# A change to a kernel

A Trainium2 kernel in raw Bass. Each change is traced through the code before it is run; then its result is given, and at the end why.

## The inputs

From the reference program:

~~~python
D_MODEL = 1024
BATCH = 1
SEQ = 256
DEPTH = 1
N_META = 16
N_HEADS = 16
N_KV_HEADS = 4
HEAD_DIM = 64
Q_PER_KV = N_HEADS // N_KV_HEADS
Q_DIM = N_HEADS * HEAD_DIM
KV_DIM = N_KV_HEADS * HEAD_DIM
WINDOW = 128
ATT_BLOCK = 128
N_BUCKETS = 32
MAX_DISTANCE = 128
SSM_EXPAND = 2
D_INNER = SSM_EXPAND * D_MODEL
SSM_HEAD_DIM = 64
N_SSM_HEADS = D_INNER // SSM_HEAD_DIM
N_GROUPS = 4
HEADS_PER_GROUP = N_SSM_HEADS // N_GROUPS
D_STATE = 128
CONV_WIDTH = 4
CONV_DIM = D_INNER + 2 * N_GROUPS * D_STATE
CHUNK = 128
DT_MIN = 0.001
DT_MAX = 0.1
N_EXPERTS = 32
TOP_K = 4
D_FF = D_MODEL
SWIGLU_ALPHA = 1.702
SWIGLU_LIMIT = 7.0
MOE_BLOCK = 256
N_BRANCHES = 2
EPS = 1e-5
IN_SIZES = (Q_DIM, KV_DIM, KV_DIM, D_INNER, CONV_DIM, N_SSM_HEADS, N_BRANCHES * D_MODEL)
IN_DIM = sum(IN_SIZES)
kernel_name = "hybrid_swa_ssd_moe_block"
_drawn_inputs = setup_inputs
def setup_inputs(seed: int = 0) -> dict:
    key = jax.random.key(seed)
    ks = jax.random.split(key, 24)
    def nrm(k, shape, scale):
        return jax.random.normal(k, shape, jnp.float32) * scale
    def gain(k, shape):
        return 1.0 + nrm(k, shape, 0.02)
    dt0 = jnp.exp(jax.random.uniform(ks[8], (DEPTH, N_SSM_HEADS), jnp.float32)
                  * (math.log(DT_MAX) - math.log(DT_MIN)) + math.log(DT_MIN))
    return {
        "x": nrm(ks[0], (BATCH, SEQ, D_MODEL), 1.0),
        "meta_tokens": nrm(ks[1], (N_META, D_MODEL), 1.0),
        "rel_bias": nrm(ks[2], (N_BUCKETS, N_HEADS), 0.5),
        "norm_mix_g": gain(ks[3], (DEPTH, D_MODEL)),
        "w_in": nrm(ks[4], (DEPTH, D_MODEL, IN_DIM), D_MODEL ** -0.5),
        "attn_sinks": nrm(ks[5], (DEPTH, N_HEADS), 0.5),
        "conv_w": nrm(ks[6], (DEPTH, CONV_WIDTH, CONV_DIM), CONV_WIDTH ** -0.5),
        "conv_b": nrm(ks[7], (DEPTH, CONV_DIM), 0.01),
        "dt_bias": dt0 + jnp.log(-jnp.expm1(-dt0)),
        "a_log": jnp.log(jax.random.uniform(ks[9], (DEPTH, N_SSM_HEADS), jnp.float32, 1.0, 16.0)),
        "d_skip": gain(ks[10], (DEPTH, N_SSM_HEADS)),
        "ssm_norm_g": gain(ks[11], (DEPTH, D_INNER)),
        "w_attn_br": nrm(ks[12], (DEPTH, Q_DIM, D_MODEL), Q_DIM ** -0.5),
        "w_ssm_br": nrm(ks[13], (DEPTH, D_INNER, D_MODEL), D_INNER ** -0.5),
        "w_out": nrm(ks[14], (DEPTH, D_MODEL, D_MODEL), D_MODEL ** -0.5),
        "norm_ffn_g": gain(ks[15], (DEPTH, D_MODEL)),
        "w_router": nrm(ks[16], (DEPTH, D_MODEL, N_EXPERTS), D_MODEL ** -0.5),
        "b_router": nrm(ks[17], (DEPTH, N_EXPERTS), 0.01),
        "w_exp_in": nrm(ks[18], (DEPTH, N_EXPERTS, D_MODEL, 2 * D_FF), D_MODEL ** -0.5),
        "b_exp_in": nrm(ks[19], (DEPTH, N_EXPERTS, 2 * D_FF), 0.01),
        "w_exp_out": nrm(ks[20], (DEPTH, N_EXPERTS, D_FF, D_MODEL), D_FF ** -0.5),
        "b_exp_out": nrm(ks[21], (DEPTH, N_EXPERTS, D_MODEL), 0.01),
        "norm_final_g": gain(ks[22], (D_MODEL,)),
    }
def setup_inputs(seed=0):
    import zlib
    import numpy as np
    out = dict(_drawn_inputs(seed))
    spreads = {}
    factors = {'attn_sinks': 8.0, 'b_exp_in': 8.0, 'b_exp_out': 8.0, 'norm_final_g': 2.83}
    for name, (base, spread) in spreads.items():
        noise = np.random.default_rng([zlib.crc32(name.encode()), seed]).standard_normal(out[name].shape)
        drawn = base * np.exp(spread * noise) if base else spread * noise
        out[name] = jnp.asarray(drawn.astype(out[name].dtype))
    for name, factor in factors.items():
        out[name] = (out[name] * factor).astype(out[name].dtype)
    return out
~~~

## The kernel

This version passes the check below. Parts that the changes do not touch are left out, as marked.

~~~python
import math
from contextlib import ExitStack
import numpy as np
import concourse.bass as bass
from concourse import mybir
F32 = mybir.dt.float32
BF16 = mybir.dt.bfloat16
U32 = mybir.dt.uint32
I32 = mybir.dt.int32
ALU = mybir.AluOpType
ACT = mybir.ActivationFunctionType
AX = mybir.AxisListType.X
P = 128
D = 1024
KT = D // P
META = 16
SEQ = 256
NT = META + SEQ
BLK = 128
HEADS, KV, HD = 16, 4, 64
NB, MAXD, WINDOW = 32, 128, 128
# ... lines 22 to 31 left out
EPS = 1e-5
ALPHA, LIMIT = 1.702, 7.0
COL_Q, COL_K, COL_V, COL_Z = 0, 1024, 1280, 1536
# ... lines 35 to 41 left out
FSLOTS = 7
# ... lines 43 to 45 left out
VL = 400
# ... lines 47 to 60 left out
class Chain:
    def __init__(self, eng, sem, base=0):
        self.eng, self.sem, self.base, self.n = eng, sem, base, 0
    def link(self, ins):
        self.n += 1
        ins.then_inc(self.sem, 1)
        self.eng.wait_ge(self.sem, self.base + self.n)
def hybrid_layer(nc, x, meta, rel, g_mix, w_in, sinks, conv_w, conv_b, dt_bias, a_log, d_skip, g_ssm,
                 w_att, w_ssm, w_out, g_ffn, w_rt, b_rt, w1, b1, w2, b2, g_fin, c_sq, c_oh, out):
    ctx = ExitStack()
    with ctx:
        def sb(name, shape, dt=F32):
            return ctx.enter_context(nc.sbuf_tensor(name, shape, dt))
        def sem(name):
            return ctx.enter_context(nc.semaphore(name))
        ring = sb("ring", [P, SLOTS, SLOT])
        squares = sb("squares", [P, 5, P])
        ident, tri_le, tri_gt, ones, iota2 = (squares[:, i, :] for i in range(5))
# ... lines 79 to 81 left out
        cols = sb("cols", [P, 152])
        col_cw, col_cb = cols[:, 0:96], cols[:, 96:120]
        col_gmix, col_gffn, col_gssm = cols[:, 120:128], cols[:, 128:136], cols[:, 136:152]
        dtb, alog, dskip, brt = (sb(n, [P, 32]) for n in ("dtb", "alog", "dskip", "brt"))
        sink_nat, sink_p = sb("sink_nat", [P, HEADS]), sb("sink_p", [P, HEADS])
        half_neg = sb("half_neg", [P, 8])
        ssq, rstd = sb("ssq", [P, 8]), sb("rstd", [P, 8])
        dts = sb("dts", [P, 7, 96])
# ... lines 90 to 92 left out
        tab = sb("tab", [NB + 1, 2, HEADS])
# ... lines 94 to 105 left out
        uT = at(0, KT, NT)
# ... lines 107 to 110 left out
        R = 11520
        qT = at(R, KT, SEQ)
        kT = at(R + 2048, KV // 2, NT)
        vTC = at(R + 3136, 3, KV * HD)
        toep = at(R + 3904, HEADS, LK)
        xin = at(R + 3904, 3, D)
        dtT = at(6400, NT)
        logit = at(R + 10560, 2, 2, LK)
        ohs = at(R + 10560, 2, VL)
        avec = at(R + 11360, 2, VL)
        pT = at(R + 12224, 2, 640)
# ... lines 122 to 146 left out
        upart = at(R + 10240, 3, 2, D, dt=BF16)
# ... lines 148 to 153 left out
        s2 = at(5760, SEQ)
        gwt = at(6016, 2, P)
        usel = at(R + 4096, KT, CAP)
# ... lines 157 to 162 stand in the diff
        wtok = at(SM + 176, 2, 40)
        ident3 = at(SM + 256, 40)
        ofl = at(SM + 296, 8)
# ... lines 166 to 175 left out
        gfin, fin = odd_bufs[0][:, 0:D], odd_bufs[0][:, D:3 * D].rearrange("p (c d) -> p c d", c=2)
        bank = [ctx.enter_context(nc.psum_tensor(f"bank{i}", [P, 512], F32)) for i in range(8)]
        bias_rows = nc.dram_tensor("bias_rows", (HEADS, 2, VL), F32, kind="Internal").ap()
        slot_loaded = [sem(f"slot_loaded{i}") for i in range(SLOTS)]
# ... lines 180 to 186 stand in the diff
        zeros_set, sq_done, ssq_ready, rstd_ready, un_ready, acc_final, tail_chain = (sem(n) for n in (
            "zeros_set", "sq_done", "ssq_ready", "rstd_ready", "un_ready", "acc_final", "tail_chain"))
        tile_ready, tile_saved = sem("tile_ready"), sem("tile_saved")
        rows_T, cols_saved, tab_ready, avec_ready, avec_saved = (sem(n) for n in (
            "rows_T", "cols_saved", "tab_ready", "avec_ready", "avec_saved"))
        a_ready, cum_ready, decay_ready, alog_exp, nabs_ready, dt_exp = (sem(n) for n in (
            "a_ready", "cum_ready", "decay_ready", "alog_exp", "nabs_ready", "dt_exp"))
        qk_ready, logit_done, max_ready, exp_ready, p_ready, pt_ready, ptm_saved, ptb_saved, pv_ready, ya_saved = (
            sem(n) for n in ("qk_ready", "logit_done", "max_ready", "exp_ready", "p_ready", "pt_ready",
                             "ptm_saved", "ptb_saved", "pv_ready", "ya_saved"))
        conv_ready, csig_ready, xs_ready, tr_ready, tr_saved, xdec0_ready, st0_ready, st0_saved, z_ready, z_saved = (
            sem(n) for n in ("conv_ready", "csig_ready", "xs_ready", "tr_ready", "tr_saved", "xdec0_ready",
                             "st0_ready", "st0_saved", "z_ready", "z_saved"))
        au_ready, seg_ready, e_ready, m_ready, y_ready, y_done, yn_ready = (sem(n) for n in (
            "au_ready", "seg_ready", "e_ready", "m_ready", "y_ready", "y_done", "yn_ready"))
        gate_ready, gate_saved, branch_used, gsig_ready, m_done, h_ready, h_done = (sem(n) for n in (
            "gate_ready", "gate_saved", "branch_used", "gsig_ready", "m_done", "h_ready", "h_done"))
        u2_ready, u2_saved, lg_ready, b2_cleared, topexp_in, topexp_ready, mask_ready, rank_ready, up_done, resid_done = (
            sem(n) for n in ("u2_ready", "u2_saved", "lg_ready", "b2_cleared", "topexp_in", "topexp_ready", "mask_ready", "rank_ready", "up_done", "resid_done",
                             ))
        b1_ready, flag_ready, hid_ready = sem("b1_ready"), sem("flag_ready"), sem("hid_ready")
        g_ready, gat_ready, s2_ready, s2_saved, usel_ready, glu_ready, esig_ready, hs_ready, hT_ready, hT_saved = (
            sem(n) for n in ("g_ready", "gat_ready", "s2_ready", "s2_saved", "usel_ready", "glu_ready",
                             "esig_ready", "hs_ready", "hT_ready", "hT_saved"))
        b_ready, gw_ready, ye_saved, last_sc_ready, fin_ready = (sem(n) for n in (
            "b_ready", "gw_ready", "ye_saved", "last_sc_ready", "fin_ready"))
        def cols_of(w, c0, kt=KT, k0=0, n=256):
            return w[k0 * P:(k0 + kt) * P, c0:c0 + n].rearrange("(k p) c -> p k c", p=P)
        def slot_view(s, *shape):
            names = "abc"[:len(shape)]
            return ring[:, s, 0:int(np.prod(shape))].rearrange(
                f"p ({' '.join(names)}) -> p {' '.join(names)}", **{names[i]: shape[i] for i in range(len(shape))})
        chunks = []
        def add(*parts):
# ... lines 221 to 238 stand in the diff
        cz = [[add((lambda s: slot_view(s, 4, 512), cols_of(w_in, COL_Z + 512 * n, kt=4, k0=4 * h, n=512)))
               for h in range(2)] for n in range(4)]
        w_att_v = w_att.rearrange("(j h r d) c -> h j d r c", j=2, h=2, r=4)
        def att_branch_chunk(dp):
            parts = []
            for half in range(2):
                for j in range(2):
                    parts.append((lambda s, half=half, j=j: slot_view(s, KT, 256)[64 * half:64 * half + 64, 4 * j:4 * j + 4, :],
                                  w_att_v[half, j, :, :, 256 * dp:256 * dp + 256]))
            return add(*parts)
        ca = [att_branch_chunk(dp) for dp in range(2)]
        cs = []
        for dp in range(4):
            if dp >= 2:
                ca.append(att_branch_chunk(dp))
            cs.append([add((K8, cols_of(w_ssm, 256 * dp, k0=k0))) for k0 in (0, 8)])
        co = [add((lambda s: slot_view(s, 2, 1024), cols_of(w_out, 0, kt=2, k0=2 * i, n=1024))) for i in range(4)]
        FRONT = len(chunks)
        loaded_at, seen = [], [0] * SLOTS
        for n, parts in enumerate(chunks):
            seen[n % FSLOTS] += 16 * len(parts)
# ... lines 260 to 269 stand in the diff
        def branch_chunk(j):
            dp, bi = branch_order[j]
            return (ca[dp], *cs[dp])[bi]
# ... lines 273 to 281 stand in the diff
            for n in pair:
                released[n] = (z_ready, 2 * i + 2)
        for dp in range(4):
            for n in cg[dp]:
                released[n] = (gate_ready, 2 * dp + 2)
            for bi, n in enumerate((ca[dp], *cs[dp])):
                released[n] = (branch_used, branch_order.index((dp, bi)) + 1)
        for n in co:
            released[n] = (h_ready, 2)
# ... lines 291 to 310 left out
            src += [w2_v[ahead:][one, h].rearrange("e p f -> p (e f)") for h in range(2)]
            return src
        G_PASS, EXP = E + 2, E + 1
# ... lines 314 to 322 stand in the diff
                    dst = dst.rearrange("p (c f) -> p c f", c=2)
                sp.dma_start(dst, src).then_inc(loaded, 16)
            sources = expert_sources(0), expert_sources(1)
            for n, parts in enumerate(chunks):
                if n == ca[0] + FSLOTS + 1:
                    sp.wait_ge(y_done, 8)
                    for i in range(2):
                        fetch(i, sources[0][i], 0)
                if n == co[0]:
                    sp.wait_ge(tile_ready, T_END)
                    fetch(2, sources[0][2], 0)
                if n >= FSLOTS:
                    sp.wait_ge(*released[n - FSLOTS])
                for dst, src in parts:
                    sp.dma_start(dst(n % FSLOTS), src).then_inc(slot_loaded[n % FSLOTS], 16)
            def first_experts():
                sp.wait_ge(branch_used, 12)
                fetch(3, sources[0][3], 0)
                fetch(4, sources[0][4], 0)
                sp.wait_ge(m_done, 8)
                fetch(5, sources[0][5], 0)
                sp.wait_ge(h_ready, 2)
                for i in range(3):
                    fetch(i, sources[1][i], 1)
                sp.wait_ge(lg_ready, 1)
                fetch(3, sources[1][3], 1)
            def doubled(sources, odd, used):
                for i in DOUBLED:
                    sp.wait_ge(slot_used, used + (i + 1))
                    fetch(i, sources[i], odd)
            def single(sources, odd, used):
                for i in range(DOUBLED.stop, PARTS):
                    sp.wait_ge(slot_used, used + (i + 1))
# ... lines 356 to 372 left out
            sp.wait_ge(flag_ready, 1)
            more = sp.value_load(ofl[0:1, 0:1].bitcast(I32), min_val=0, max_val=1)
            with sp.If(more):
# ... lines 376 to 383 left out
                sp.wait_ge(slot_used, PASSES * E * PARTS - PARTS + 1)
            sp.wait_ge(slot_used, E * PARTS - PARTS + 1)
            sp.dma_start(gfin, bass.AP(g_fin.tensor, 0, [[0, P], [1, D]])).then_inc(gfin_in, 16)
            for c in range(2):
                sp.wait_ge(fin_ready, c + 1)
                sp.dma_start(out[c * P:(c + 1) * P, :], fin[:, c, :]).then_inc(out_done, 16)
# ... lines 390 to 404 stand in the diff
            pool.dma_start(wdt[:, :, :], cols_of(w_in, COL_DT, n=SH)).then_inc(vec_in, 16)
            pool.dma_start(wrt[:, :, :].rearrange("p (s k) e -> p s k e", k=2), w_rt.rearrange("(s p k) e -> p s k e", p=P, k=2)).then_inc(vec_in, 16)
# ... lines 407 to 413 stand in the diff
                pool.dma_start(toep[:, :, 0:META], toeplitz(0, 0, META)).then_inc(toep_in, 16)
                pool.dma_start(toep[:, :, META:NT], toeplitz(META, 1, SEQ)).then_inc(toep_in, 16)
                pool.dma_start(toep[:, :, NT:NT + META], toeplitz(BLK, 0, META)).then_inc(toep_in, 16)
                pool.dma_start(toep[:, :, NT + META:LK], toeplitz(BLK + META, 1, BLK)).then_inc(toep_in, 16)
            for n in range(1, 7):
                rsqrt(n)
                if n == 2:
                    pool.wait_ge(y_done, 8)
                    pool.dma_start(xres, x.rearrange("(c p) d -> p c d", p=P)).then_inc(xres_in, 16)
                    pool.wait_ge(tile_ready, T_END)
# ... lines 424 to 431 left out
                    for half in range(2):
                        pool.dma_start(ysb[CAP * half:CAP * half + E, :], b2[:, 512 * half:512 * half + 512]).then_inc(b2_in, 16)
        @block.scalar
# ... lines 435 to 461 stand in the diff
            def tile(p):
                act.wait_ge(tile_ready, p + 1)
# ... lines 464 to 474 stand in the diff
                if i == 4:
                    saved(sc.activation(dtT[0:SH, :], tile(T_DT)[0:SH, 0:NT], ACT.Copy))
                saved(sc.activation(qT[:, i, ::-1], tile(T_Q[i])[:, 0:SEQ], ACT.Copy))
                if i == 4:
                    b = tile(T_DTT)
                    ch.link(sc.activation(dts[0:META, 2, 0:SH], b[0:META, 0:SH], ACT.Copy))
                    saved(sc.activation(dts[:, 2, SH:3 * SH], b[:, SH:3 * SH], ACT.Copy))
            act.wait_ge(vec_in, 7 * 16)
            sc.activation(dts[:, 6, 0:SH], alog[:, :], ACT.Exp).then_inc(alog_exp, 1)
            act.wait_ge(nabs_ready, 1)
            sc.activation(dts[:, 4, :], dts[:, 3, :], ACT.Exp).then_inc(dt_exp, 1)
# ... lines 486 to 504 left out
            def att_save_y(t):
                act.wait_ge(pv_ready, t + 1)
                sc.activation(yaT[:, t, :].rearrange("p (c q) -> p c q", c=2)[:, :, ::-1],
                              bank[7][:, 0:SEQ].rearrange("p (c q) -> p c q", c=2), ACT.Copy).then_inc(ya_saved, 1)
            def gate_save(d):
                act.wait_ge(gate_ready, d + 1)
                sc.activation(gsig[:, d, :], bank[2 + d % 2][:, :], ACT.Copy).then_inc(gate_saved, 1)
# ... lines 512 to 531 left out
            def conv_tr(i):
# ... lines 533 to 537 left out
                if i < 4:
                    ch.link(sc.activation(bTC[0:META, 0, i * P:(i + 1) * P], b[0:META, 0:P], ACT.Copy))
                    sc.activation(bTC[:, 1, i * P:(i + 1) * P], b[:, P:2 * P], ACT.Copy).then_inc(tr_saved, 1)
                else:
# ... lines 542 to 545 left out
                    sc.activation(xTC[:, :, j * P:(j + 1) * P],
                                  b[:, P:3 * P].rearrange("p (c n) -> p c n", c=2), ACT.Copy).then_inc(tr_saved, 1)
            def st0_save(g):
                act.wait_ge(st0_ready, g + 1)
                sc.activation(hst[:, g, :], bank[6][:, :], ACT.Copy).then_inc(st0_saved, 1)
            def z_evict(it):
# ... lines 552 to 556 left out
                sc.activation(ztmp[:, it % 2, :], z_bank(it)[:, :], ACT.Copy).then_inc(z_saved, 1)
# ... lines 558 to 590 left out
            for i in range(16):
                act.wait_ge(tile_ready, T_Y + i + 1)
                saved(sc.activation(yT[:, i, :], bank[4 + i % 4][:, 0:SEQ], ACT.Copy,
                                    scale=col_gssm[:, i:i + 1]))
# ... lines 595 to 613 left out
            def s2_save(n):
                act.wait_ge(s2_ready, n + 1)
                sc.activation(s2, bank[6][:, 0:SEQ], ACT.Copy).then_inc(s2_saved, 1)
            def expert(t):
                for half in range(2):
                    act.wait_ge(glu_ready, t * 2 + half + 1)
                    sc.activation(sig[:, half, :], glu[:, half, :], ACT.Sigmoid, scale=ALPHA).then_inc(esig_ready, 1)
                s2_save(t + 1)
                for half in range(2):
                    act.wait_ge(hT_ready, t * 2 + half + 1)
                    sc.activation(hT[:, half, :, :], bank[4 + half][:, 0:256].rearrange("p (b n) -> p b n", b=2),
                                  ACT.Copy).then_inc(hT_saved, 1)
                act.wait_ge(slot_used, t * PARTS + PARTS)
                sc.activation(ysb, bank[6][:, :], ACT.Copy).then_inc(ye_saved, 1)
            act.wait_ge(s2_ready, 1)
            sc.activation(s2[:, 0:P], bank[6][:, 0:P], ACT.Copy).then_inc(ye_saved, 1)
            sc.activation(s2[:, P:SEQ], bank[6][:, P:SEQ], ACT.Copy).then_inc(s2_saved, 1)
# ... lines 631 to 637 left out
            for i in range(4):
                act.wait_ge(last_sc_ready, i + 1)
                squared(sc.activation(glu.rearrange("p a b -> p (a b)"), bank[i][:, :], ACT.Square,
                                      accum_out=ssq[:, i:i + 1]), 13 + i + 1)
        @block.vector
        def _(dve):
            v = nc.vector
            ch = Chain(dve, dve_chain)
            def done(ins, s, val):
# ... lines 647 to 665 stand in the diff
            raw, nabs, ex, tt, acc1 = (dts[:, i, :] for i in (2, 3, 4, 5, 1))
            c3 = (lambda v_: v_.rearrange("p (c h) -> p c h", c=3))
            bc = (lambda v_: v_.unsqueeze(1).to_broadcast([P, 3, SH]))
            dve.wait_ge(tile_saved, T_DTT + 1)
            ch.link(v.tensor_tensor(c3(raw), c3(raw), bc(dtb[:, :]), ALU.add))
            ch.link(v.tensor_scalar(tt, raw, -1.0, None, ALU.mult))
            done(v.tensor_tensor(nabs, raw, tt, ALU.min), nabs_ready, 1)
            ch.link(v.tensor_scalar(raw, raw, 0.0, None, ALU.max))
            dve.wait_ge(dt_exp, 1)
            ch.link(v.tensor_scalar(tt, ex, 2.0, None, ALU.add))
# ... lines 676 to 735 left out
            def conv(i):
                ct = conv_tiles[i]
                w = (lambda k: col_cw[:, k * 24 + ct:k * 24 + ct + 1])
                dve.wait_ge(tile_saved, T_X + i + 1)
# ... lines 740 to 798 left out
            def group_scale(half):
                dve.wait_ge(sq_done, 3 + 4 * (half + 1))
                m = ssq[:, 4 * half:4 * half + 4]
                done(v.tensor_scalar(m, m, float(G) / DI, EPS, ALU.mult, ALU.add), ssq_ready, 2 + half)
            def group_norm(half):
                dve.wait_ge(rstd_ready, 2 + half)
# ... lines 805 to 844 left out
            for d in range(8):
# ... lines 846 to 854 left out
                done(v.tensor_tensor(mT[:, d, :], gmul[:, d % 2, 0:256], gmul[:, d % 2, 256:512], ALU.add), m_done, d + 1)
            dve.wait_ge(xres_in, 16)
            for c in range(2):
                dve.wait_ge(h_ready, c + 1)
                for n in range(2):
                    done(v.tensor_tensor(acc[:, c, 512 * n:512 * n + 512], bank[2 * c + n][:, :],
                                         xres[:, c, 512 * n:512 * n + 512], ALU.add), h_done, 2 * c + n + 1)
                dve.wait_ge(sq_done, 12 + c)
                done(v.tensor_scalar(ssq[:, c:c + 1], ssq[:, c:c + 1], 1.0 / D, EPS, ALU.mult, ALU.add), ssq_ready, 4 + c)
                dve.wait_ge(rstd_ready, 4 + c)
                dve.wait_ge(b1_spread, 32)
                done(v.tensor_scalar(un[:, c, :].rearrange("p (s k q) -> p s q k", s=4, k=2),
                                     acc[:, c, :].rearrange("p (s q k) -> p s q k", s=4, k=2),
                                     rstd[:, c:c + 1], None, ALU.mult), un_ready, 4 + c)
                ch.link(v.tensor_copy(upart[:, 0, c, :], un[:, c, :]))
                dve.wait_ge(resid_done, c + 1)
                ch.link(v.tensor_tensor(ures[:, c, :], un[:, c, :], upart[:, 0, c, :], ALU.subtract))
                ch.link(v.tensor_copy(upart[:, 1, c, :], ures[:, c, :]))
                ch.link(v.tensor_tensor(ures[:, c, :], ures[:, c, :], upart[:, 1, c, :], ALU.subtract))
                done(v.tensor_copy(upart[:, 2, c, :], ures[:, c, :]), up_done, c + 1)
            ch.link(v.tensor_tensor(tri_lt_b, tri_le, ident, ALU.subtract))
# ... lines 876 to 879 left out
            for i in range(3):
                ch.link(v.tensor_copy(ident3[E * i:E * i + E, 0:E], ident[E * i:E * i + E, E * i:E * i + E]))
# ... lines 882 to 921 left out
            def usel_save(n):
                dve.wait_ge(gat_ready, n + 1)
                v.tensor_tensor(usel, bank[7][:, :].rearrange("p (k s) -> p k s", k=KT),
                                col_gffn.unsqueeze(2).to_broadcast([P, KT, CAP]), ALU.mult).then_inc(usel_ready, 1)
# ... lines 926 to 979 left out
            for c in range(2):
                dve.wait_ge(sq_done, 13 + 2 * c + 2)
                tail.link(v.tensor_tensor(ssq[:, 4 + c:5 + c], ssq[:, 2 * c:2 * c + 1], ssq[:, 2 * c + 1:2 * c + 2], ALU.add))
                done(v.tensor_scalar(ssq[:, 4 + c:5 + c], ssq[:, 4 + c:5 + c], 1.0 / D, EPS, ALU.mult, ALU.add), ssq_ready, 6 + c)
                dve.wait_ge(rstd_ready, 6 + c)
                for n in range(2):
                    ins = v.scalar_tensor_tensor(fin[:, c, 512 * n:512 * n + 512], bank[2 * c + n][:, :], rstd[:, 4 + c:5 + c],
                                                 gfin[:, 512 * n:512 * n + 512], ALU.mult, ALU.mult)
                ins.then_inc(fin_ready, 1)
        @block.tensor
        def _(pe):
# ... lines 991 to 997 stand in the diff
            for k in range(2):
                ins = tn.transpose(bank[4][:, 160 + 4 * k:164 + 4 * k], gffn4[0:4, k::2], ident[0:4, 0:4])
            ins.then_inc(rows_T, 1)
            pe.wait_ge(tab_ready, 1)
            mm(bank[5][0:HEADS, 0:VL], tab[0:NB + 1, 1, :], ohs[0:NB + 1, 0, :], True, True)
            mm(bank[6][0:HEADS, 0:VL], tab[0:NB + 1, 1, :], ohs[0:NB + 1, 1, :], True, True).then_inc(avec_ready, 1)
            def tile(p):
                if p >= 4:
                    pe.wait_ge(tile_saved, p - 3)
                return bank[p % 4]
# ... lines 1008 to 1035 stand in the diff
                    b = tile(T_DT)
                    pe.wait_ge(vec_in, 7 * 16)
# ... lines 1038 to 1047 stand in the diff
                    for c, (t0, t1) in enumerate(spans):
                        ins = tn.transpose(b[0:t1 - t0, SH * c:SH * c + SH], dtT[0:SH, t0:t1], ident[0:SH, 0:SH])
                    ready(ins)
            pe.wait_ge(avec_saved, 1)
            pe.wait_ge(tile_saved, T_X)
            def att_qk(t):
                if t >= 1:
                    pe.wait_ge(logit_done, 2 * t)
                for queries, k1, c0 in ((slice(0, BLK), NT, 0), (slice(BLK, SEQ), META + BLK, NT)):
# ... lines 1057 to 1085 left out
            def gate_half(h):
# ... lines 1087 to 1090 left out
                arrived(pe, n)
                wg = slot_view(n % FSLOTS, KT, 256)
                for k in range(KT):
                    ins = mm(bank[2 + d % 2][:, 256 * gi:256 * gi + 256], wg[:, k, P * (d % 2):P * (d % 2) + P],
                             uT[:, k, META:NT], k == 0, k == KT - 1)
                if gi:
                    ins.then_inc(gate_ready, 1)
            att_qk(0)
# ... lines 1099 to 1104 stand in the diff
            ins.then_inc(cum_ready, 1)
            pe.wait_ge(decay_ready, 1)
            for _ in range(GATE_FIRST - 4):
# ... lines 1108 to 1131 left out
            def state0(g):
# ... lines 1133 to 1135 left out
                mm(bank[6][:, :], bTC[:, 0, P * g:P * g + P], xdec0, True, True).then_inc(st0_ready, 1)
            def z_tile(it):
                g, c = divmod(it, 2)
                t0 = META + BLK * c
# ... lines 1140 to 1148 left out
            def ssd_seg(it):
                g, c = divmod(it, 2)
                t0 = META + BLK * c
# ... lines 1152 to 1155 left out
                mm(cb_bank(it)[:, 0:BLK], bT[:, g, t0:t0 + BLK], cT[:, g, t0:t0 + BLK], True, True)
                for j in range(2):
                    ins = mm(bank[j][:, :], tri_gt, au[:, it % 2, 4 * j:4 * j + 4, :], True, True)
                ins.then_inc(seg_ready, 1)
            for i in range(24 + 5):
# ... lines 1161 to 1167 stand in the diff
                if i == 2:
                    pe.wait_ge(ya_saved, 8)
                    pe.wait_ge(zeros_set, 2)
                if 0 <= i - 2 < 24:
                    conv_transposes(i - 2)
                if i == 25:
                    pe.wait_ge(tile_saved, T_Y)
# ... lines 1175 to 1177 left out
            def ssd_y(it):
                g, c = divmod(it, 2)
                t0 = META + BLK * c
# ... lines 1181 to 1199 left out
            def branch(j, halves=(0, 1)):
# ... lines 1201 to 1203 left out
                c0 = 0 if bi == 0 else 256
# ... lines 1205 to 1216 left out
            for i in range(16):
                pe.wait_ge(yn_ready, 4 if i < 8 else 8)
                if i >= 4:
                    pe.wait_ge(tile_saved, T_Y + i - 3)
                b = bank[4 + i % 4]
                for c in range(2):
                    ins = tn.transpose(b[:, P * c:P * c + P], zy[:, c, P * i:P * i + P], ident)
                ready(ins)
                if i in (3, 7):
                    branch(1, (i // 4,))
            for j in range(2, 12):
                if branch_order[j][1]:
                    pe.wait_ge(tile_saved, T_Y + 8 * branch_order[j][1])
                branch(j)
            def ffn_transposes(c):
                pe.wait_ge(un_ready, 4 + c)
                for k in range(KT):
                    ins = tn.transpose(bank[4 + 2 * c + k // 4][:, P * (k % 4):P * (k % 4) + P], un[:, c, P * k:P * k + P], ident)
                    if k % 4 == 3:
                        ins.then_inc(u2_ready, 1)
            def router(c):
                for k in range(KT):
                    if k % 4 == 0:
                        pe.wait_ge(u2_saved, 2 * c + k // 4 + 1)
                    ins = mm(bank[4][:, E * c:E * c + E], u2T[:, k, P * c:P * c + P], wrt[:, k, :], k == 0, k == KT - 1)
# ... lines 1242 to 1272 left out
            mm(bank[5][:, 2 * E:3 * E], ones_b, maskb[:, 1, :], False, True).then_inc(rank_ready, 1)
# ... lines 1274 to 1353 left out
            for c in range(2):
                for half in range(2):
                    r = slice(CAP * half, CAP * half + CAP)
                    mm(bank[2 * c + half][:, :], s2[r, P * c:P * c + P], ysb[r, :], False, True).then_inc(last_sc_ready, 1)
def kernel(**inputs):
# ... lines 1359 to 1371 left out
    squares = np.stack([i[:, None] == i[None, :], i[:, None] <= i[None, :], i[:, None] > i[None, :],
# ... lines 1373 to 1385 left out
~~~

## The check

Each version is built for the chip and then run in the instruction-level simulator with its race detector on. The run must end, and the outputs must be finite and agree with the reference within bounds. A version can fail by a data race, a semaphore race, a deadlock, NaN or inf, wrong values, a read of memory that it has not written, or a refusal by the build. The simulator fills memory that was never written with NaN and refuses most reads of bytes that still belong to an earlier tile.

## Change 1, to the kernel above

~~~diff
--- before.py
+++ after.py
@@ -157,6 +157,7 @@
         hT = at(R + 4608, 2, 2, P)
         lin = hsw = at(R + 5120, 2, 256)
         SM = R + 13312
+        xT_bank = [0, 1, 2, 3, 7, 4, 2, 3]
         gsel = at(SM, 2, CAP, dt=BF16)
         bsel = at(SM + 64, CAP, dt=BF16)
         pos = at(SM + 96, 2, 40)
@@ -180,7 +181,10 @@
         slot_used = sem("slot_used")
         even_loaded = [sem(f"even_loaded{i}") for i in range(PARTS)]
         odd_loaded = [sem(f"odd_loaded{i}") for i in DOUBLED]
-        x_in, const_in, vec_in, row_in, rel_in = (sem(n) for n in ("x_in", "const_in", "vec_in", "row_in", "rel_in"))
+        const_in, vec_in, row_in, rel_in = (sem(n) for n in ("const_in", "vec_in", "row_in", "rel_in"))
+        x_in, ident_in = [sem(f"x_in{c}") for c in range(3)], sem("ident_in")
+        xT_ready, uT_even, uT_odd, pads_set, last_ssq, last_rstd, meta_ready = (sem(n) for n in (
+            "xT_ready", "uT_even", "uT_odd", "pads_set", "last_ssq", "last_rstd", "meta_ready"))
         toep_out, toep_in, xres_in, b1_in, b1_spread, b2_in, gfin_in, out_done = (sem(n) for n in (
             "toep_out", "toep_in", "xres_in", "b1_in", "b1_spread", "b2_in", "gfin_in", "out_done"))
         dve_chain, act_chain = sem("dve_chain"), sem("act_chain")
@@ -221,18 +225,9 @@
             chunks.append(parts)
             return len(chunks) - 1
         K8 = (lambda s: slot_view(s, KT, 256))
-        ck = add((K8, cols_of(w_in, COL_K)))
-        cvv = add((K8, cols_of(w_in, COL_V)))
-        cq = []
-        for j in range(2):
-            for r in range(0, 4, 2):
-                parts = []
-                for half in range(2):
-                    c0 = COL_Q + (8 * j + 4 * half + r) * HD
-                    for i in range(2):
-                        parts.append((lambda s, half=half, i=i: slot_view(s, KT, 2, 128)[:, :, i, HD * half:HD * half + HD],
-                                      cols_of(w_in, c0 + HD * i, n=HD)))
-                cq.append(add(*parts))
+        K4 = (lambda s: slot_view(s, 4, 512))
+        ckv = [add((K4, cols_of(w_in, COL_K, kt=4, k0=4 * h, n=512))) for h in range(2)]
+        cq = [[add((K4, cols_of(w_in, COL_Q + 512 * j, kt=4, k0=4 * h, n=512))) for h in range(2)] for j in range(2)]
         cg = [[add((K8, cols_of(w_in, COL_G + D * gi + 256 * dp))) for gi in range(2)] for dp in range(4)]
         conv_tiles = [16 + i for i in range(8)] + list(range(16))
         cx = [add((K8, cols_of(w_in, COL_X + conv_tiles[2 * i] * P))) for i in range(12)]
@@ -260,10 +255,10 @@
             loaded_at.append(seen[n % FSLOTS])
         def arrived(eng, n):
             eng.wait_ge(slot_loaded[n % FSLOTS], loaded_at[n])
-        T_U, T_K, T_V = 0, 8, 10
-        T_DT, T_DTT = 17, 19
-        T_Q = [13, 14, 15, 16, 18, 20, 21, 22]
-        T_X = 23
+        T_K, T_V = 0, 2
+        T_DT, T_DTT = 9, 11
+        T_Q = [5, 6, 7, 8, 10, 12, 13, 14]
+        T_X = 15
         T_Y = T_X + 24
         T_END = T_Y + 16
         branch_order = [(0, 0), (1, 0), (0, 1), (0, 2), (1, 1), (1, 2)] + [(dp, bi) for dp in (2, 3) for bi in range(3)]
@@ -273,9 +268,10 @@
         def branch_done(dp):
             return branch_order.index((dp, 2)) + 1
         released = [None] * FRONT
-        released[ck], released[cvv] = (tile_ready, T_K + 2), (tile_ready, T_V + 3)
-        for i, n in enumerate(cq):
-            released[n] = (tile_ready, T_Q[2 * i + 1] + 1)
+        for h in range(2):
+            released[ckv[h]] = (tile_ready, T_V + 3)
+            for j in range(2):
+                released[cq[j][h]] = (tile_ready, T_Q[4 * j + 3] + 1)
         for i, n in enumerate(cx):
             released[n] = (tile_ready, T_X + 2 * i + 2)
         for i, pair in enumerate(cz):
@@ -314,9 +310,11 @@
         block = ctx.enter_context(nc.Block())
         @block.sync
         def _(sp):
-            sp.dma_start(xin[:, 1:3, :], x.rearrange("(c p) d -> p c d", p=P)).then_inc(x_in, 16)
-            sp.dma_start(xin[0:META, 0, :], meta).then_inc(x_in, 16)
-            sp.wait_ge(row_in, 5 * 16)
+            sp.dma_start(xin[0:META, 0, :], meta).then_inc(x_in[0], 16)
+            for c in range(2):
+                sp.dma_start(xin[:, c + 1, :], x[c * P:(c + 1) * P, :]).then_inc(x_in[c + 1], 16)
+            sp.dma_start(tab[0:NB, 0, :], rel).then_inc(rel_in, 16)
+            sp.dma_start(ohs[0:NB + 1, :, :], c_oh).then_inc(rel_in, 16)
             def fetch(i, src, odd):
                 dst, loaded = expert_buf(i, odd)
                 if i >= 4:
@@ -390,15 +388,15 @@
             sp.wait_ge(out_done, 32)
         @block.gpsimd
         def _(pool):
-            pool.dma_start(ohs[0:NB + 1, :, :], c_oh).then_inc(rel_in, 16)
-            pool.dma_start(tab[0:NB, 0, :], rel).then_inc(rel_in, 16)
-            norms = ((0, 3), (0, 4), (4, 8), (0, 1), (1, 2), (4, 5), (5, 6))
+            norms = ((0, 2), (0, 4), (4, 8), (0, 1), (1, 2), (4, 5), (5, 6))
             def rsqrt(n):
                 pool.wait_ge(ssq_ready, n + 1)
                 a, b = norms[n]
                 pool.tensor_tensor(rstd[:, a:b], ssq[:, a:b], half_neg[:, a:b],
                                    ALU.pow).then_inc(rstd_ready, 1)
             rsqrt(0)
+            pool.wait_ge(last_ssq, 1)
+            pool.tensor_tensor(rstd[:, 2:3], ssq[:, 2:3], half_neg[:, 2:3], ALU.pow).then_inc(last_rstd, 1)
             for dst, src, n in ((dtb, dt_bias, SH), (alog, a_log, SH), (dskip, d_skip, SH), (brt, b_rt, E),
                                 (sink_nat, sinks, HEADS)):
                 pool.dma_start(dst[:, :], bass.AP(src.tensor, 0, [[0, P], [1, n]])).then_inc(vec_in, 16)
@@ -407,7 +405,7 @@
             pool.wait_ge(avec_saved, 1)
             pool.dma_start(bias_rows, avec[0:HEADS, :, :]).then_inc(toep_out, 16)
             pool.wait_ge(toep_out, 16)
-            pool.wait_ge(tile_ready, T_U + 8)
+            pool.wait_ge(xT_ready, 8)
             def toeplitz(x0, half, n):
                 return bass.AP(bias_rows.tensor, half * VL + x0, [[1, P], [2 * VL, HEADS], [1, n]])
             with nc.allow_non_contiguous_dma(reason="short runs of the bias"):
@@ -435,27 +433,33 @@
         def _(act):
             sc = nc.scalar
             ch = Chain(act, act_chain)
-            act.dma_start(squares[:, :, :], c_sq).then_inc(const_in, 16)
+            act.dma_start(ident, c_sq[:, 0, :]).then_inc(ident_in, 16)
             act.dma_start(rows[0:96, 0, :], conv_w.rearrange("w (i c) -> (w i) c", c=P)).then_inc(row_in, 16)
             act.dma_start(rows[96:120, 0, :], conv_b.rearrange("(i c) -> i c", c=P)).then_inc(row_in, 16)
             act.dma_start(rows[0:8, 1, :], g_mix.rearrange("(i c) -> i c", c=P)).then_inc(row_in, 16)
             act.dma_start(gffn4[0:4, :], g_ffn.rearrange("(s c) -> s c", s=4)).then_inc(row_in, 16)
             act.dma_start(rows[8:24, 1, :], g_ssm.rearrange("(i c) -> i c", c=P)).then_inc(row_in, 16)
+            act.dma_start(squares[:, 1:5, :], c_sq[:, 1:5, :]).then_inc(const_in, 16)
             def squared(ins, val):
                 ins.then_inc(sq_done, 1)
                 act.wait_ge(sq_done, val)
-            act.wait_ge(x_in, 32)
             act.wait_ge(zeros_set, 1)
             for c, r in ((0, META), (1, P), (2, P)):
+                act.wait_ge(x_in[c], 16)
                 squared(sc.activation(uT.rearrange("p k n -> p (k n)")[0:r, 0:D], xin[0:r, c, :], ACT.Square,
                                       accum_out=ssq[0:r, c:c + 1]), c + 1)
+            act.wait_ge(rstd_ready, 1)
+            sc.activation(xin[0:META, 0, :], xin[0:META, 0, :], ACT.Copy, scale=rstd[0:META, 0:1]).then_inc(meta_ready, 1)
             act.wait_ge(rows_T, 1)
+            ch.link(sc.activation(cols[:, 120:128], bank[4][:, 128:136], ACT.Copy))
             ch.link(sc.activation(cols[:, 0:120], bank[4][:, 0:120], ACT.Copy))
-            ch.link(sc.activation(cols[:, 120:128], bank[4][:, 128:136], ACT.Copy))
             ch.link(sc.activation(cols[:, 136:152], bank[4][:, 136:152], ACT.Copy))
             sc.activation(col_gffn.rearrange("p (s k) -> p k s", k=2), bank[4][:, 160:168].rearrange("p (k s) -> p k s", k=2),
                           ACT.Copy).then_inc(cols_saved, 1)
             act.wait_ge(cols_saved, 1)
+            for k in range(0, KT, 2):
+                act.wait_ge(xT_ready, k + 1)
+                sc.activation(uT[:, k, :], bank[xT_bank[k]][:, 0:NT], ACT.Copy, scale=col_gmix[:, k:k + 1]).then_inc(uT_even, 1)
             act.wait_ge(avec_ready, 1)
             ch.link(sc.activation(avec[0:HEADS, 0, :], bank[5][0:HEADS, 0:VL], ACT.Copy))
             sc.activation(avec[0:HEADS, 1, :], bank[6][0:HEADS, 0:VL], ACT.Copy).then_inc(avec_saved, 1)
@@ -464,11 +468,10 @@
                 return bank[p % 4]
             def saved(ins):
                 ins.then_inc(tile_saved, 1)
-            for k in range(KT):
-                saved(sc.activation(uT[:, k, :], tile(T_U + k)[:, 0:NT], ACT.Copy, scale=col_gmix[:, k:k + 1]))
             for j in range(2):
                 b = tile(T_K + j)
                 saved(sc.activation(kT[:, j, :], b[:, 0:NT], ACT.Copy))
+            act.wait_ge(pads_set, 1)
             for c, r in ((0, META), (1, P), (2, P)):
                 saved(sc.activation(vTC[0:r, c, :], tile(T_V + c)[0:r, 0:256], ACT.Copy))
             for i in range(8):
@@ -647,19 +650,28 @@
                 ins.then_inc(s, 1)
                 dve.wait_ge(s, val)
             ch.link(v.memset(half_neg[:, :], -0.5))
-            ch.link(v.memset(ssq[:, :], 1.0))
-            ch.link(v.memset(dts[:, :, :], 0.0))
+            done(v.memset(ssq[:, :], 1.0), zeros_set, 1)
             ch.link(v.memset(tab[NB:NB + 1, :, :], 1.0))
-            ch.link(v.memset(vTC[:, :, :], 0.0))
-            done(v.memset(pT[:, :, :], 0.0), zeros_set, 1)
             dve.wait_ge(rel_in, 32)
             done(v.tensor_copy(tab[0:NB + 1, 1, :].rearrange("p (j r h) -> p j r h", j=2, r=4),
                                tab[0:NB + 1, 0, :].rearrange("p (j h r) -> p j r h", j=2, h=2)), tab_ready, 1)
+            dve.wait_ge(sq_done, 2)
+            done(v.tensor_scalar(ssq[:, 0:2], ssq[:, 0:2], 1.0 / D, EPS, ALU.mult, ALU.add), ssq_ready, 1)
             dve.wait_ge(sq_done, 3)
-            done(v.tensor_scalar(ssq[:, 0:3], ssq[:, 0:3], 1.0 / D, EPS, ALU.mult, ALU.add), ssq_ready, 1)
-            dve.wait_ge(rstd_ready, 1)
-            for c, r in ((0, META), (1, P), (2, P)):
-                done(v.tensor_scalar(xin[0:r, c, :], xin[0:r, c, :], rstd[0:r, c:c + 1], None, ALU.mult), un_ready, c + 1)
+            done(v.tensor_scalar(ssq[:, 2:3], ssq[:, 2:3], 1.0 / D, EPS, ALU.mult, ALU.add), last_ssq, 1)
+            for c in range(1, 3):
+                if c == 1:
+                    dve.wait_ge(rstd_ready, 1)
+                else:
+                    dve.wait_ge(last_rstd, 1)
+                done(v.tensor_scalar(xin[:, c, :], xin[:, c, :], rstd[:, c:c + 1], None, ALU.mult), un_ready, c)
+            dve.wait_ge(cols_saved, 1)
+            for k in range(1, KT, 2):
+                dve.wait_ge(xT_ready, k + 1)
+                done(v.tensor_scalar(uT[:, k, :], bank[xT_bank[k]][:, 0:NT], col_gmix[:, k:k + 1], None, ALU.mult), uT_odd, k // 2 + 1)
+            ch.link(v.memset(vTC[:, :, :], 0.0))
+            ch.link(v.memset(dts[:, :, :], 0.0))
+            done(v.memset(pT[:, :, :], 0.0), pads_set, 1)
             dve.wait_ge(vec_in, 7 * 16)
             ch.link(v.tensor_copy(sink_p[:, :].rearrange("p (j r h) -> p j r h", j=2, r=4),
                                   sink_nat[:, :].rearrange("p (j h r) -> p j r h", j=2, h=2)))
@@ -991,7 +1003,7 @@
             tn = nc.tensor
             def mm(o, lhsT, rhs, first, last):
                 return tn.matmul(o, lhsT, rhs, start=first, stop=last, skip_group_check=True)
-            pe.wait_ge(const_in, 16)
+            pe.wait_ge(ident_in, 16)
             pe.wait_ge(row_in, 5 * 16)
             tn.transpose(bank[4][:, 0:120], rows[0:120, 0, :], ident[0:120, 0:120])
             tn.transpose(bank[4][:, 128:152], rows[0:24, 1, :], ident[0:24, 0:24])
@@ -1008,28 +1020,36 @@
             def ready(ins):
                 ins.then_inc(tile_ready, 1)
             spans = ((0, META), (META, META + BLK), (META + BLK, NT))
-            pe.wait_ge(un_ready, 3)
+            pe.wait_ge(un_ready, 2)
+            pe.wait_ge(meta_ready, 1)
             for k in range(KT):
-                b = tile(T_U + k)
+                if k == 5:
+                    pe.wait_ge(cols_saved, 1)
+                if k == 6:
+                    pe.wait_ge(uT_even, 2)
+                if k == 7:
+                    pe.wait_ge(uT_odd, 2)
                 for c, (t0, t1) in enumerate(spans):
-                    ins = tn.transpose(b[:, t0:t1], xin[0:t1 - t0, c, k * P:(k + 1) * P], ident[0:t1 - t0, 0:t1 - t0])
-                ready(ins)
-            def project(p, n, w, cols_n):
+                    ins = tn.transpose(bank[xT_bank[k]][:, t0:t1], xin[0:t1 - t0, c, k * P:(k + 1) * P], ident[0:t1 - t0, 0:t1 - t0])
+                ins.then_inc(xT_ready, 1)
+            def project(p, ns, w, cols_n):
                 b = tile(p)
-                arrived(pe, n)
                 for k in range(KT):
+                    if k % (KT // len(ns)) == 0:
+                        arrived(pe, ns[k * len(ns) // KT])
+                    if p == T_K and k % 2 == 0:
+                        pe.wait_ge(uT_even, k // 2 + 1)
+                    if p == T_K and k % 2 == 1:
+                        pe.wait_ge(uT_odd, k // 2 + 1)
                     ins = mm(b[:, 0:cols_n], w(k), uT[:, k, NT - cols_n:NT], k == 0, k == KT - 1)
                 ready(ins)
-            pe.wait_ge(tile_saved, T_U + 8)
+            wkv = [slot_view(ckv[h] % FSLOTS, 4, 512) for h in range(2)]
             for j in range(2):
-                wk = slot_view(ck % FSLOTS, KT, 256)
-                project(T_K + j, ck, lambda k, j=j, wk=wk: wk[:, k, P * j:P * j + P], NT)
-            wv = slot_view(cvv % FSLOTS, KT, 256)
+                project(T_K + j, ckv, lambda k, j=j: wkv[k // 4][:, k % 4, P * j:P * j + P], NT)
             for c, (t0, t1) in enumerate(spans):
                 b = tile(T_V + c)
-                arrived(pe, cvv)
                 for k in range(KT):
-                    ins = mm(b[0:t1 - t0, 0:256], uT[:, k, t0:t1], wv[:, k, :], k == 0, k == KT - 1)
+                    ins = mm(b[0:t1 - t0, 0:256], uT[:, k, t0:t1], wkv[k // 4][:, k % 4, 256:512], k == 0, k == KT - 1)
                 ready(ins)
             for i in range(8):
                 if i == 4:
@@ -1038,10 +1058,14 @@
                     for k in range(KT):
                         ins = mm(b[0:SH, 0:NT], wdt[:, k, :], uT[:, k, :], k == 0, k == KT - 1)
                     ready(ins)
-                n = cq[i // 2]
-                wq = slot_view(n % FSLOTS, KT, 2, 128)
-                r = i % 2
-                project(T_Q[i], n, lambda k, wq=wq, r=r: wq[:, k, r, :], SEQ)
+                wq = [slot_view(cq[i // 4][h] % FSLOTS, 4, 512).rearrange("p k (f r d) -> p k f r d", f=2, r=4) for h in range(2)]
+                b = tile(T_Q[i])
+                for k in range(KT):
+                    if k % 4 == 0:
+                        arrived(pe, cq[i // 4][k // 4])
+                    for f in range(2):
+                        ins = mm(b[HD * f:HD * f + HD, 0:SEQ], wq[k // 4][:, k % 4, f, i % 4, :], uT[:, k, META:NT], k == 0, k == KT - 1)
+                ready(ins)
                 if i == 4:
                     b = tile(T_DTT)
                     pe.wait_ge(tile_saved, T_DT + 1)
@@ -1099,6 +1123,7 @@
             half_units = iter(range(16))
             for _ in range(4):
                 gate_half(next(half_units))
+            pe.wait_ge(const_in, 16)
             pe.wait_ge(a_ready, 1)
             for i, m in enumerate((tri_le, tri_gt, ones)):
                 ins = mm(bank[7][:, 96 * i:96 * i + 96], m, aa, True, True)
@@ -1161,7 +1186,7 @@
                 if i < 24:
                     n = cx[i // 2]
                     wx = slot_view(n % FSLOTS, KT, 256)
-                    project(T_X + i, n, lambda k, wx=wx, i=i: wx[:, k, P * (i % 2):P * (i % 2) + P], NT)
+                    project(T_X + i, (n,), lambda k, wx=wx, i=i: wx[:, k, P * (i % 2):P * (i % 2) + P], NT)
                 if i == 24:
                     pe.wait_ge(tile_saved, T_X + 21)
                     z_tile(0)
~~~

### Trace

1. Hunks in order.
 - `xT_bank = [0, 1, 2, 3, 7, 4, 2, 3]`: PSUM banks for the eight uT transposes.
 - Semaphores: `x_in` becomes three; new are `ident_in`, `xT_ready`, `uT_even`, `uT_odd`, `pads_set`, `last_ssq`, `last_rstd`, `meta_ready`.
 - Chunks: `ck, cvv` and four `cq` become `ckv` (2) and `cq` (2x2), each of shape 4x512.
 - Tile numbers: `T_U` goes, and all the others drop by 8.
 - `released` is rewritten for the new chunks.
 - SP queue: three x loads plus rel and oh; its `row_in` wait goes.
 - Pool: `norms[0]` is (0,2), an extra power on column 2, and the toep wait is on `xT_ready`.
 - ACT: the ident load is split off, meta is scaled, even uT rows are copied, and it waits on `pads_set`.
 - DVE: memsets move, norms are split, odd uT rows are copied; `un_ready` is raised for c=1,2 only.
 - PE: transposes, `project`, K/V/Q and a late `const_in` wait.

2. Chunk geometry. There were 6 chunks before cg and there are 2 + 4 = 6 now. A slot holds 4*512 = 2048 elements, the same as 8*256. Columns 1024..1535 cover K (256) and V (256), and V reads `[256:512]`. Q column 512j + 256f + 64r + d equals the old (8j + 4half + r)*64 with i = 4j + r, so the heads match. Release values: `T_V + 3` = 5 for ckv, `T_Q[3] + 1` = 9 and `T_Q[7] + 1` = 15 for cq. Each is the tile count after the last user of the chunk.

3. Q writes `b[HD * f:HD * f + HD, 0:SEQ]` as two interleaved groups in one bank. Does the second `start` erase the first group? The Trainium skill's PSUM page puts the clear at bank x written quadrants: f=0 covers partitions 0-63 and f=1 covers 64-127, so they are independent. Start partitions 0 and 64 are lawful column tiles.

4. uT banks, k = 0..7. k=4 uses bank 7, with no earlier printed use. k=5 uses bank 4, which held rows and gains; `pe.wait_ge(cols_saved, 1)` follows ACT's four reads, the first three of them linked. k=6 reuses bank 2 after `uT_even` 2 (k=0,2 copied). k=7 reuses bank 3 after `uT_odd` 2 (k=1,3 copied). Banks 5 and 6 keep the avec results until ACT copies them.

5. Does K tile 0 write bank 0 while ACT still reads it? `project` waits `uT_even` 1 before its k=0 matmul. By k=7 it has waited for 4 of each, so banks 1, 2 and 3 are free for tiles 1, 2 and 3. Tile 4 waits `tile_saved` 1. T_X = 15 keeps the bank phase of 23, since both are 3 mod 4.

6. Square scratch: ACT writes `uT` flat 0..1023, which overlaps rows k=0..3. DVE's first odd copy follows `sq_done` 3, and ACT's own even copies follow its waits in `squared`. Nothing is open there.

7. Norm path. ssq columns 0,1 are handled at `sq_done` 2 and column 2 at 3, so ACT's column 2 accumulation is disjoint from the first DVE operation. half_neg and ssq are set before `zeros_set`. Pool's extra operation raises `last_rstd`, leaving `rstd_ready` with one increment per `rsqrt`. Hence `ssq_ready` values 2+half, 4+c and 6+c and `rstd_ready` values still line up.

8. Moved memsets: vTC, dts and pT precede `pads_set`. ACT waits on it before the first vTC write and hence before its dts writes. DVE's own dts use comes later. `zeros_set` still receives one increment here, so the later wait for 2 keeps its count. tab row 32 is separate from the DMA into rows 0..31, and DVE waits `rel_in` 32, both of whose increments now come from SP.

9. xin and toep share bytes. Pool waits `xT_ready` 8, which follows PE's last xin read; PE had waited `un_ready` 2 and `meta_ready` 1, hence all xin writers. The split squares load: PE waits `ident_in` before its transposes and `const_in` before the tri_le matmul. DVE's later `tri_le` read should follow through `cum_ready`, by waits in left-out lines.

10. Counts on `un_ready`. The old loop `for c, r in ((0, META), (1, P), (2, P))` did `done(..., un_ready, c + 1)`, leaving 3. The new `for c in range(1, 3)` does `done(..., un_ready, c)`, leaving 2. The meta rows now raise `meta_ready` instead. Is there a later user of absolute values? In the FFN norm, DVE runs `done(v.tensor_scalar(un[:, c, :]..., un_ready, 4 + c)`, and `done` is `ins.then_inc(s, 1)` followed by `dve.wait_ge(s, val)`. PE runs `pe.wait_ge(un_ready, 4 + c)` in `ffn_transposes`. No hunk touches either.

11. Run it: before, c=0 took 3 to 4 and the wait for 4 passed. Now c=0 takes 2 to 3 and DVE waits for 4. The only other printed increment is c=1's, which sits behind this wait on DVE. PE waits for 4 too.

12. Could a left-out line supply the missing increment? In the old version such a line before this point would have brought the count to 4 before `un[:, 0]` was written, so that PE's wait would not guard the tile and a race would follow. The old arithmetic 3 + 1 = 4 is exact, and the diff adds no other increment. `group_norm` belongs to `yn_ready`, on which PE waits for 4 and 8. The suspicion stands.

13. After that stop, DVE never reaches `upart`, the router or the experts; Pool, SP and ACT then stall on their later waits.

14. Weighing: no race, unwritten read or illegal operand emerged in the reworked front part. The `un_ready` shortfall is certain on every schedule: DVE waits for 4 on a semaphore that stops at 3. The forecast is a hang at the FFN norm.

Verdict before the run: it deadlocks (chance of passing: 3 in 100).

### Result

The version deadlocked.

~~~text
DeadlockException: Deadlock detected!
simulate(): machine quiescent with 50 timeline(s) still parked — deadlock:
  core 0 I-1207: parked on SemWait { wait: SyncWait { sync_type: semaphore, id: 202, ant_name: Some("u2_ready"), wait_mode: sem_ge_imm, wait_value: Some(1), wait_reg: None }, receive_overhead_ns: 8 }
  core 0 I-173: parked on SemWait { wait: SyncWait { sync_type: semaphore, id: 200, ant_name: Some("h_ready"), wait_mode: sem_ge_imm, wait_value: Some(2), wait_reg: None }, receive_overhead_ns: 0 }
  core 0 I-2415: parked on SemWait { wait: SyncWait { sync_type: semaphore, id: 152, ant_name: Some("un_ready"), wait_mode: sem_ge_imm, wait_value: Some(4), wait_reg: None }, receive_overhead_ns: 7 }
[cut]
~~~

## Trying a fix

Steps 10 and 11 hold: the third line is DVE's or PE's wait for `un_ready` 4, short by one increment. `u2_ready` 1 and `h_ready` 2 are other semaphores' waits; the list is cut. A third front increment restores every later value, even in unprinted lines.

~~~diff
--- before.py
+++ after.py
@@ -670,5 +670,5 @@
                 dve.wait_ge(xT_ready, k + 1)
                 done(v.tensor_scalar(uT[:, k, :], bank[xT_bank[k]][:, 0:NT], col_gmix[:, k:k + 1], None, ALU.mult), uT_odd, k // 2 + 1)
-            ch.link(v.memset(vTC[:, :, :], 0.0))
+            done(v.memset(vTC[:, :, :], 0.0), un_ready, 3)
             ch.link(v.memset(dts[:, :, :], 0.0))
             done(v.memset(pT[:, :, :], 0.0), pads_set, 1)
~~~

`un_ready` reaches 3 in the front, so the FFN writes raise 4 and 5 as waited for. The early PE wait for 2 is safe: DVE issues the third increment after its own wait for 2. The memset stays ordered before `pads_set`, and `Chain` counts its own links. The main risk is a second fault in the router or experts that the deadlock hid; the front reached the FFN without one being reported. Chance of passing: 88 in 100.

The patched version passed the check.

The run confirms that the third increment ends the deadlock and that the forecast's hidden second fault did not show; the patched version was not run on a chip. The patch cures: PE's wait for 4 again passes only after `un[:, 0, :]` is written. It adds no wait on another engine, but it ties the count to a `vTC` memset unrelated to the norm. Lowering both printed values to `3 + c` was another place to mend.

## Why change 1 failed

The rule is the code's own arithmetic: `done` raises its semaphore by one and then waits for an absolute value, so that value should equal all earlier increments plus one: a larger value does not pass unless something else adds the rest, and a smaller one can pass before the instruction has finished. Before the change the three row groups of the first norm left 3, and 3 + 1 matched `4 + c` at c=0. A chip would likely hang too: the Trainium skill's page on debugging hangs names unsatisfiable semaphore waits as a cause (not run).

The trace in hindsight. The forecast was right. Steps 10 and 11 decided it, and they hold.

Step 7's counts recount correctly: one `rstd_ready` per `rsqrt`, one `ssq_ready` at the start.

Step 9 left DVE's `tri_le` order to omitted lines, and step 12 argued about omitted increments; the result settles the latter, since the semaphore did not reach 4. The stop itself does not prove the reworked front part free of races; the patched version, which alters one line of that part and passed, supports that in the simulator.

To carry over. When a change moves part of a loop to another engine or semaphore, count the increments that the old semaphore loses and recheck every later absolute wait on it, including those in lines the diff does not touch.
